# A change to a kernel

A Trainium2 kernel in raw Bass. Each change is traced through the code before it is run; then its result is given, and at the end why.

## The inputs

From the reference program:

~~~python
D_MODEL = 1024
BATCH = 1
SEQ = 512
DEPTH = 1
MIX_WIDTH = D_MODEL
HEAD_DIM = 64
ATT_WIDTH = MIX_WIDTH // 2
ATT_HEADS = ATT_WIDTH // HEAD_DIM
IDX_HEADS = 4
IDX_DIM = HEAD_DIM
TOPK_MAX = 256
Q_BLOCK = 128
ROPE_THETA = 10000.0
INDEXER_SCALE = (IDX_HEADS ** -0.5) * (IDX_DIM ** -0.5)
SSD_WIDTH = MIX_WIDTH - ATT_WIDTH
SSD_HEAD_DIM = 64
SSD_HEADS = SSD_WIDTH // SSD_HEAD_DIM
SSD_GROUPS = 2
D_STATE = 64
CONV_WIDTH = 4
CONV_CH = SSD_WIDTH + 2 * SSD_GROUPS * D_STATE
CHUNK = 128
N_GROUPS_MOE = 4
EXPERTS_PER_GROUP = 4
N_EXPERTS = N_GROUPS_MOE * EXPERTS_PER_GROUP
TOP_K_IN_GROUP = 2
EXPERT_FF = 256
ALPHA = (2 * DEPTH) ** 0.25
BETA = (8 * DEPTH) ** -0.25
LN_EPS = 1e-5
IN_SPLIT_SIZES = (ATT_WIDTH, HEAD_DIM, HEAD_DIM, IDX_HEADS * IDX_DIM, IDX_DIM, IDX_HEADS, SSD_WIDTH, CONV_CH, SSD_HEADS)
IN_WIDTH = sum(IN_SPLIT_SIZES)
IN_SPLIT_POINTS = tuple(int(v) for v in np.cumsum(IN_SPLIT_SIZES)[:-1])
DEPTH_2 = 2
MEM_LEN = 256
RNN_WIDTH = D_MODEL
def setup_inputs(seed=0):
    out = dict(first_inputs(seed))
    for name, value in second_inputs(seed + 1).items():
        if name != "x":
            out[name + "_2"] = value
    return out
def setup_inputs(seed=0):
    import zlib
    import numpy as np
    out = dict(_drawn_inputs(seed))
    spreads = {}
    factors = {'conv_b': 5.777,
     'b_route_group': 18.599,
     'b_route_expert': 8.0,
     'conv_b_2': 6.6,
     'b_rg_2': 200.0,
     'b_ig_2': 64.0,
     'sinks_2': 24.508}
    for name, (base, spread) in spreads.items():
        noise = np.random.default_rng([zlib.crc32(name.encode()), seed]).standard_normal(out[name].shape)
        drawn = base * np.exp(spread * noise) if base else spread * noise
        out[name] = jnp.asarray(drawn.astype(out[name].dtype))
    for name, factor in factors.items():
        out[name] = (out[name] * factor).astype(out[name].dtype)
    return out
~~~

## The kernel

This version passes the check below. Parts that the changes do not touch are left out, as marked.

~~~python
from collections import Counter
from contextlib import ExitStack
import numpy as np
import concourse.bass as bass
from concourse import mybir
ALU = mybir.AluOpType
ACT = mybir.ActivationFunctionType
F32 = mybir.dt.float32
F32R = mybir.dt.float32r
I32 = mybir.dt.int32
AX = mybir.AxisListType
P = 128
T = 512
NT = T // P
D = 1024
KD = D // P
HD = 64
# ... lines 18 to 20 left out
A_HEADS, I_HEADS, TOPK = 8, 4, 128
# ... lines 22 to 24 left out
IDX_SCALE = (I_HEADS ** -0.5) * (HD ** -0.5)
Q0, KV0, IQ0, IK0, Z0, XBC0, DT0 = 0, 512, 640, 896, 964, 1476, 2244
LAYERS, MEM = 2, 256
# ... lines 28 to 31 left out
SLAB, RING = 1024, 3
TAIL = 3
N_IN, N_FIRST = 19, 27
# ... lines 35 to 88 left out
    rot1, rot2, dup, swap = (np.zeros((P, P), np.float32) for _ in range(4))
# ... lines 90 to 99 left out
        dup[d, m] = 1.0
# ... lines 101 to 117 left out
    turned = (np.arange(P) % HD < 16)[:, None]
# ... lines 119 to 121 left out
def build(nc, A, out):
    KB = 1024
    top = [(nc.sbuf_base + 63) // 64 * 64]
    def place(name, shape, dtype=F32, offset=None):
        size = 4 * int(np.prod(shape[1:]))
        if offset is None:
            offset, top[0] = top[0], (top[0] + size + 63) // 64 * 64
        else:
            offset = arena + int(offset * KB)
        return nc.alloc_sbuf_tensor_at(name, shape, dtype, offset=offset)
    ring_at = top[0]
    w_raw = place("w_raw", [P, RING, SLAB])
    w_hi = place("w_hi", [P, RING, SLAB], F32R)
# ... lines 135 to 138 left out
    x_hi = place("x_hi", [P, KD, T], F32R)
    x_lo = place("x_lo", [P, KD, T], F32R)
# ... lines 141 to 159 left out
    iw = place("iw", [P, NT, I_HEADS])
# ... lines 161 to 178 left out
    consts = {}
    at = 0
    for name, width in CONSTS:
        consts[name] = const[:, at:at + width]
        at += width
    ident = consts["ident"]
    ps = nc.alloc_psum_tensor("ps", [P, 8, 512], F32)
    pf = place("pf", [P, 14, T], F32, 0)
    zt = place("zt", [P, NT, 512], F32, 30)
    mb = place("mb", [P, NT, T], F32, 38)
    sc1 = place("sc1", [P, 2, 2, T], F32, 46)
    pt1 = place("pt1", [P, 2, 2, T], F32, 54)
    ot1 = place("ot1", [P, NT, D], F32, 62)
    vt1 = place("vt1", [P, NT, HD], F32, 78)
    ix = place("ix", [P, 4, T], F32, 46)
    rl = place("rl", [P, 4, T], F32, 54)
    ones = place("ones", [P, T], F32, 62)
    kz = place("kz", [P, T], F32, 79)
    iz = place("iz", [P, T], F32, 83)
    cz = place("cz", [P, 2, T], F32, 56)
    narrow_f = place("narrow_f", [20, T], F32, 64)
# ... lines 200 to 218 left out
    early = (x_at - arena) / KB
# ... lines 220 to 222 left out
    ehd = place("ehd", [P, 2, 256], F32, early + 10.0625)
    eh = place("eh", [P, 2, 256], F32R, early + 12.0625)
    el = place("el", [P, 2, 256], F32R, 87)
    ysum = place("ysum", [P, NT, D], F32, early)
# ... lines 227 to 233 stand in the diff
    kv_tail = [place(f"kv_tail{i}", [P, SLAB], F32, 4 * i) for i in range(6)]
    kv_stage = [place(f"kv_stage{i}", [P, T], F32, early + 2 * i) for i in range(4)]
# ... lines 236 to 242 left out
        return kv_front[f - 20] if f < 22 else kv_beside if f < 26 else kv_tail[f - 26]
    def kv_staged(u):
# ... lines 245 to 251 stand in the diff
    ys = nc.dram_tensor("ys", (BLOCKS * P, D), F32, kind="Internal").ap()
    qf = place("qf", [P, 8, T], F32, 0)
# ... lines 254 to 289 left out
    UNITS1 = [(i, p) for i in range(NT) for p in range(A_HEADS // 2)]
    UNITS2 = [(i, p) for p in range(Q_HEADS2 // 2) for i in range(NT)]
    UNITS3 = [(i, p) for i in range(NT) for p in range(X_HEADS // 2)]
    def width1(unit):
        return (unit[0] + 1) * P
    def width2(unit):
        return 2 * P if unit[0] else P
    def width3(unit):
# ... lines 298 to 305 stand in the diff
        s = {name: sem(name) for name in PHASE_SEMS}
        nums = sorted(v.num for v in s.values())
        assert nums == list(range(nums[0], nums[0] + len(nums)))
        phase_range = range(nums[0], nums[-1] + 1)
        raw_landed = [sem(f"raw_landed{i}") for i in range(RING)]
# ... lines 311 to 318 left out
        mem_landed, mem_turned, mem_copied = sem("mem_landed"), sem("mem_turned"), sem("mem_copied")
        kv_landed = [sem(f"kv_landed{i}") for i in range(KV_LANDINGS)]
        kv_half, kv_full, kv_out = sem("kv_half"), sem("kv_full"), sem("kv_out")
# ... lines 322 to 327 left out
            def at(self, more):
                return self.n + more
# ... lines 330 to 332 left out
            def at(self, name, more):
                return self.n[name] + more
# ... lines 335 to 339 left out
        def f_pair(v, c0, width=256):
            for h in range(2):
                yield v[:, 4 * h:4 * h + 4, c0:c0 + width]
        def rows_of(v, ks_, c0=0):
            for k in ks_:
# ... lines 345 to 351 stand in the diff
            yield w[:, :, DT0:DT0 + 8]
            for h in range(4):
                yield w[:, 2 * h:2 * h + 2, Z0:Z0 + 512]
# ... lines 355 to 384 left out
        def _(sync):
            slab = Count()
            def load(src):
                slot = slab.n % RING
                if slab.n >= RING:
                    sync.wait_ge(lo_done, slab.at(1 - RING))
                k, n = src.shape[1], src.shape[2]
                sync.dma_start(w_raw[:, slot, :k * n].rearrange("p (k n) -> p k n", k=k), src)\
                    .then_inc(raw_landed[slot], 16)
                slab.n += 1
            def load_kv(f):
                l, r = f // KV_UNITS, f % KV_UNITS
                sync.dma_start(kv_slab(f)[:, :].rearrange("p (k n) -> p k n", k=KD),
                               view(A["ckv_w_2"][l])[:, :, P * r:P * r + P]).then_inc(kv_landed[f % KV_LANDINGS], 16)
# ... lines 399 to 407 stand in the diff
                        load_kv(f)
                load(src)
# ... lines 410 to 474 left out
        def _(pool):
# ... lines 476 to 501 left out
        def _(pe):
# ... lines 503 to 506 left out
            def mm(o, a, b, first=True, last=True, inc=None):
                ins = pe.matmul(o, a, b, start=first, stop=last)
                if inc is not None:
                    assert not used_later[0]
                    ins.then_inc(s[inc], 1)
                elif used_later[0]:
                    ins.then_inc(slab_used, 1)
                    used_later[0] = False
                return ins
            def flip(o, a, inc=None):
                n = a.shape[0]
                ins = pe.transpose(o, a, ident[:n, :n])
                if inc is not None:
                    assert not used_later[0]
                    ins.then_inc(s[inc], 1)
                elif used_later[0]:
                    ins.then_inc(slab_used, 1)
                    used_later[0] = False
            def flush():
                if used_later[0]:
                    pe.drain().then_inc(slab_used, 1)
                    used_later[0] = False
            def barrier():
                flush()
                pe.drain().then_inc(arrived, 1)
                pe.wait_ge(go[phase.n % 2], 1)
                pe.drain()
                phase.n += 1
                done.n.clear()
# ... lines 536 to 543 left out
            def three_t(o, xh, xl, wh, wl, first, last, inc=None):
                mm(o, xh, wh, first, False)
                mm(o, xh, wl, False, False)
                return mm(o, xl, wh, False, last, inc)
            def pair_f(banks, xh, xl, width=256, nt=T, inc="products", follow=False, ready=None):
                if follow:
                    order = ((0, 0), (0, 1), (1, 0), (1, 1), (0, 2), (1, 2), (0, 3), (1, 3))
                else:
                    order = tuple((c, kk) for c in range(2) for kk in range(4))
                for h in range(2):
                    slot = take()
                    for c, kk in order:
                        m = (P, width - P)[c]
                        k, col, end = 4 * h + kk, kk * width + c * P, kk == 3
                        if follow and c == 0:
                            pe.wait_ge(s["lo_ready"], done.at("lo_ready", k + 1))
                        if ready is not None and c == 0:
                            ready(k)
                        ins = three(ps[:m, banks[c], 0:nt], w_hi[:, slot, col:col + m], w_lo[:, slot, col:col + m],
                                    xh[:, k, 0:nt], xl[:, k, 0:nt], k == 0, k == 7,
                                    inc if (h == 1 and end) else None)
                        if h == 0 and (c, kk) == order[-1]:
                            ins.then_inc(slab_used, 1)
                used_later[0] = True
            def rows_t(xh, xl, n, norm=True, tiles=(0, 1, 2, 3), ready=None):
                def part(t, k, slot, half):
                    tk, wk = slice(t * P, t * P + P), slice(512 * half, 512 * half + 512)
                    inc = None
                    if k == n - 1:
                        inc = "products" if half else "last_half" if (norm and t == NT - 1) else None
# ... lines 574 to 581 left out
                for k in range(single):
                    slot = take()
# ... lines 584 to 600 left out
            def narrow(bank, width, follow=False):
                slot = take()
                for k in range(KD):
                    col = k * width
                    if follow:
                        pe.wait_ge(s["lo_ready"], k + 1)
                    three(ps[:, bank, :], w_hi[:, slot, col:col + P], w_lo[:, slot, col:col + P], x_hi[:, k, :],
                          x_lo[:, k, :], k == 0, k == KD - 1, "narrow_products" if k == KD - 1 else None)
                used_later[0] = True
            def narrow_to_tokens(bank, width):
                pe.wait_ge(s["narrow_copied"], 1)
                for t in range(NT):
# ... lines 613 to 618 stand in the diff
                for t in range(1 if u % 8 < 4 else 2):
                    for k in range(KD):
                        x, w = mem_t[k // 4][:, k % 4, :], raw[:, k * P:k * P + P]
                        if u % 8 < 4:
                            o, a, b = bank[:, MEM * half:MEM * half + MEM], w, x
                        else:
# ... lines 625 to 636 stand in the diff
            def to_features(src, tiles=NT, second=None):
                for k in range(KD):
                    if second is not None and k == KD // 2:
# ... lines 640 to 643 left out
            def normed_to_features(banks_in_use=True):
# ... lines 645 to 647 left out
                early = range(2 * (NT - 1))
# ... lines 649 to 655 left out
                pe.wait_ge(s["last_normalised"], done.at("last_normalised", 1))
                turn_tile(NT - 1, early, "transposed")
# ... lines 658 to 664 stand in the diff
                        return
                    if u >= 2:
                        pe.wait_ge(s["scores_read"], done.at("scores_read", u - 1))
                    scores_of(u, units[u])
                def transposes(u):
                    n = width(units[u]) // P
                    pe.wait_ge(s["probs"], done.at("probs", 2 * u + 2))
                    for h in range(2):
# ... lines 673 to 675 left out
                        for j in range(n):
                            flip(transposed_bank(u, h, by_head)[:, j * P:j * P + P], sc[:, u % 2, h, j * P:j * P + P],
                                 "probs_t" if (j == n - 1 and (by_head or h == 1)) else None)
# ... lines 679 to 779 stand in the diff
            barrier()
            for c in range(NT):
                tk = slice(c * P, c * P + P)
                for g in range(S_GROUPS):
# ... lines 784 to 787 left out
                    for h in range(4):
                        col = c * 8 + g * 4 + h
                        mm(ps[:, 2 + g, h * P:h * P + P], dt_a[:, col:col + 1].broadcast_to([P, P]), consts["tri"],
                           inc="cb_products" if h == 3 else None)
# ... lines 792 to 797 left out
                if c == 2:
                    pe.wait_ge(kv_out, 7)
                kv(12 + c)
                for g in range(S_GROUPS):
                    pe.wait_ge(s["decayed"], 2 * c + g + 1)
                    for h in range(4):
                        q = (g * 4 + h) * HD
                        mm(ps[:, 4, q:q + HD], lm[:, g, h, :], xdt[:, c, q:q + HD],
                           inc="chunk_products" if (h == 3 and g == 1) else None)
            pe.wait_ge(kv_out, 8)
            kv(16)
            kv(17)
            barrier()
# ... lines 811 to 814 left out
            barrier()
# ... lines 816 to 840 left out
            def choose_first_gates():
                pe.wait_ge(s["slots_ready"], 1)
                pe.wait_ge(kv_out, 11)
# ... lines 844 to 875 left out
            def down(u):
# ... lines 877 to 881 left out
                for k in range(2):
                    fk = slice(k * P, k * P + P)
                    for half in range(2):
                        wk = slice(k * SLAB + 512 * half, k * SLAB + 512 * half + 512)
# ... lines 886 to 921 left out
            for l in range(LAYERS):
                n0 = slab.n
                normed_to_features(banks_in_use=l > 0)
                def small(n, bank):
                    if n >= 3:
                        pe.wait_ge(s["banks_read"], done.at("banks_read", n - 2 if n < 9 else n - 1))
                    return ps[:, bank, :]
                def turn(n, bank, source, evacuated):
                    bank = small(n, bank)
                    pe.wait_ge(s["evacuated"], done.at("evacuated", evacuated))
                    mm(bank, consts["rot2"], source, inc="small_products")
# ... lines 933 to 1109 left out
                pe.wait_ge(s["values_read"], done.at("values_read", n))
# ... lines 1111 to 1119 left out
                for half, (c0, n) in enumerate(FF_HALVES):
# ... lines 1121 to 1134 left out
                    def hidden_for(k, t):
                        if k == 0 and t in tiles[::2]:
                            pe.wait_ge(s["hidden"], done.at("hidden", 2 * pairs - (2 if t == tiles[0] else 0)))
                        if t in (0, tiles[0]):
                            pe.wait_ge(s["hidden_lo"], done.at("hidden_lo", c0 + k + 1))
# ... lines 1140 to 1144 left out
        def _(act):
            slab, phase, done = Count(), Count(), Tally()
            links = [0]
            def link(ins):
                links[0] += 1
                ins.then_inc(s["act_link"], 1)
                act.wait_ge(s["act_link"], links[0])
            def barrier():
                act.drain().then_inc(arrived, 1)
                act.wait_ge(go[phase.n % 2], 1)
                act.drain()
                phase.n += 1
                links[0] = 0
                done.n.clear()
            def split(count):
                for _ in range(count):
                    n = slab.n
                    act.wait_ge(raw_landed[n % RING], 16 * (n // RING + 1))
                    if n >= RING:
                        act.wait_ge(slab_used, slab.at(1 - RING))
                    act.activation(w_hi[:, n % RING, :], w_raw[:, n % RING, :], ACT.Copy).then_inc(hi_done, 1)
                    slab.n += 1
            def load(*pairs):
                for dst, src in pairs:
                    act.dma_start(dst, src).then_inc(s["params_landed"], 16)
            def high_parts(hi, nt=T, affine=None):
                for k in range(KD):
                    act.wait_ge(s["transposed"], done.at("transposed", k + 1))
                    if affine is None:
                        act.activation(hi[:, k, 0:nt], ps[:, k, 0:nt], ACT.Copy).then_inc(s["hi_ready"], 1)
                        continue
# ... lines 1176 to 1182 stand in the diff
                    if u >= 4:
                        act.wait_ge(s["values_read"], done.at("values_read", u - 3))
                    for h in range(2):
                        act.activation(sc[:, u % 2, h, 0:w], sc[:, u % 2, h, 0:w], ACT.Exp,
                                       bias=nmax[:, u % 4, h:h + 1], accum_out=den[:, u % 4, h:h + 1])\
                           .then_inc(s["probs"], 1)
                exps(0)
# ... lines 1190 to 1197 stand in the diff
                    if by_head:
                        for h in range(2):
# ... lines 1200 to 1205 stand in the diff
                        act.activation(pt[:, u % 2, :, 0:w], src[:, :, 0:w], ACT.Copy)\
                           .then_inc(s["probs_t_copied"], 1)
            def softplus(e, x, log, u):
                act.wait_ge(s["sp_in"], done.at("sp_in", 1))
                act.activation(e, x, ACT.Exp, scale=-1.0).then_inc(s["sp_exp"], 1)
                act.wait_ge(s["sp_sum"], done.at("sp_sum", 1))
                act.activation(log, u, ACT.Ln).then_inc(s["sp_log"], 1)
            def kv_store(u):
                act.wait_ge(kv_full, u + 1)
                if u >= 4:
                    act.wait_ge(kv_stored[u % 4], 16 * (u // 4))
                if u == 12:
                    act.wait_ge(kv_stored[11 % 4], 16 * (11 // 4 + 1))
                act.activation(kv_staged(u)[:, :], ps[:, KV_BANK[u], :], ACT.Copy).then_inc(kv_out, 1)
                act.wait_ge(kv_out, u + 1)
                act.dma_start(kvs[u // 8, u % 8], kv_staged(u)[:, :]).then_inc(kv_stored[u % 4], 16)
# ... lines 1222 to 1241 left out
            def norm_high_parts():
                high_parts(x_hi, affine=lambda k: (gain_f[:, 0, k:k + 1], gain_f[:, 1, k:k + 1]))
            act.dma_start(const[:, 0:P], A["tables"][:, 0:P]).then_inc(first_landed, 16)
# ... lines 1245 to 1269 stand in the diff
                    act.wait_ge(s["scores"], 4 * (i - 1) + h + 1)
# ... lines 1271 to 1296 stand in the diff
                 (head_in[:, 0, :], A["dt_bias"][0].partition_broadcast(P)),
# ... lines 1298 to 1304 stand in the diff
            for c in range(6):
                act.activation(xc1[:, c, :], pf[:, 8 + c, :], ACT.Identity, scale=taps[:, 3, c:c + 1],
                               bias=tap_bias[:, c:c + 1]).then_inc(s["taps0"], 1)
            act.activation(head_in[:, 3, :], head_in[:, 1, :], ACT.Exp).then_inc(s["gate_exp"], 1)
            softplus(sp[:, 2, :], sp[:, 1, :], sp[:, 4, :], sp[:, 3, :])
# ... lines 1310 to 1318 stand in the diff
                               ACT.Copy).then_inc(s["tokens_x"], 1)
            act.wait_ge(s["transposed"], 5)
            act.activation(bt1[:, :, :], ps[:, 4, :].rearrange("p (t n) -> p t n", t=NT), ACT.Copy)
# ... lines 1322 to 1327 left out
            barrier()
# ... lines 1329 to 1340 left out
            barrier()
            high_parts(oh1, affine=lambda k: (1.0, 0.0) if k < 4 else (norm_w[:, k - 4:k - 3], 0.0))
            kv_store(9)
            barrier()
# ... lines 1345 to 1354 left out
            def pair_high(n):
# ... lines 1356 to 1358 left out
                act.activation(pair_h[:, n % SPLITS, :], pair_raw[n % RAWS][:, :], ACT.Copy).then_inc(pair_hi, 1)
# ... lines 1360 to 1386 left out
            act.activation(xblk[:, 0, D:ROW], ps[:, 7, 0:PER_GROUP], ACT.Copy).then_inc(s["first_gates_copied"], 1)
            for step in range(1, UNITS + 1):
# ... lines 1389 to 1392 left out
                act.activation(esg[:, u % 2, :], ps[:, u % 2, 0:256], ACT.Silu).then_inc(s["silu_unit"], 1)
# ... lines 1394 to 1415 left out
            for l in range(LAYERS):
# ... lines 1417 to 1583 left out
                units = len(UNITS3)
# ... lines 1585 to 1595 left out
                for half, (c0, n) in enumerate(FF_HALVES):
                    for p in range(n // 2):
# ... lines 1598 to 1605 left out
                        for c in range(2):
                            act.wait_ge(s["hidden"], done.at("hidden", 2 * pairs + c + 1))
                            act.activation(fh[:, 2 * p + c, :], fhd[:, c, :], ACT.Copy).then_inc(s["hidden_hi"], 1)
# ... lines 1609 to 1621 left out
        def _(dve):
            phase, done = Count(), Tally()
            links = [0]
            def link(ins):
                links[0] += 1
                ins.then_inc(s["dve_link"], 1)
                dve.wait_ge(s["dve_link"], links[0])
            def barrier():
                dve.wait_ge(arrived, 2)
                dve.drain()
                dve.sem_clear(phase_range)
                dve.sem_clear(arrived)
                dve.sem_clear(go[1 - phase.n % 2])
                dve.drain().then_inc(go[phase.n % 2], 1)
                phase.n += 1
                links[0] = 0
                done.n.clear()
# ... lines 1639 to 1660 left out
            def heads(v, n):
                return v.rearrange("p (h n) -> p h n", h=n)
            def wide(v, n):
                return v.unsqueeze(2).broadcast_to([v.shape[0], v.shape[1], n])
            def attention(units, width, sc, mask_of, scale, out_of, by_head=False):
                def front(u):
# ... lines 1667 to 1669 left out
                    if u >= 2:
                        dve.wait_ge(s["probs_t"], done.at("probs_t", 2 * (u - 1) if by_head else u - 1))
                    dst, src = sc[:, u % 2, :, 0:w], ps[:, 2 * (u % 2):2 * (u % 2) + 2, 0:w]
                    mask = mask_of(unit)
                    if mask is None:
                        dve.tensor_scalar(dst, src, scale, None, ALU.mult).then_inc(s["scores_read"], 1)
# ... lines 1676 to 1679 left out
                    dve.tensor_reduce(high, dst, AX.X, ALU.max, negate=True).then_inc(s["maxima"], 1)
                def finish(u):
                    dst, total = out_of(units[u]), den[:, u % 4, :]
# ... lines 1683 to 1689 stand in the diff
                    if u >= 3:
                        finish(u - 3)
                for u in range(len(units) - 3, len(units)):
# ... lines 1693 to 1708 left out
            def layer_norm(alpha, in_banks=True, add=None, last=False):
# ... lines 1710 to 1727 left out
                def last_half(half, ready, summed):
                    y = res[:, end, 512 * half:512 * half + 512]
                    dve.wait_ge(s[ready[0]], done.at(*ready))
                    dve.scalar_tensor_tensor(y, y, alpha, ps[:, 2 * end + half, :], ALU.mult, ALU.add).then_inc(s[summed[0]], 1)
# ... lines 1732 to 1760 left out
            def residual_gain():
# ... lines 1762 to 1766 left out
                ins.then_inc(s["gain_used"], 1)
                dve.wait_ge(s["gain_used"], done.at("gain_used", 1))
# ... lines 1769 to 1789 stand in the diff
                for h in range(I_HEADS):
                    n = 4 * (i - 1) + h + 1
                    dve.wait_ge(s["relu"], n)
# ... lines 1793 to 1795 left out
                    else:
                        dve.scalar_tensor_tensor(ix[:, i - 1, 0:w], rl[:, h, 0:w], iw[:, i, h:h + 1],
# ... lines 1798 to 1803 stand in the diff
                sc, work, eq, pre = ix[:, i - 1, 0:w], ix[:, 3, 0:w], rl[:, 0, 0:w], rl[:, 1, 0:w]
                for r in range(TOPK // 8):
                    link(dve.max(top8[:, :], sc if r == 0 else work))
# ... lines 1807 to 1817 left out
            barrier()
            attention(UNITS1, width1, sc1, lambda unit: mb[:, unit[0], 0:width1(unit)], HD ** -0.5,
                      lambda unit: heads(ot1[:, unit[0], P * unit[1]:P * unit[1] + P], 2), by_head=True)
            barrier()
# ... lines 1822 to 1860 left out
            barrier()
# ... lines 1862 to 2029 left out
                def turn(n, bank, raw, dst):
                    dve.wait_ge(s["small_products"], done.at("small_products", n))
                    dve.tensor_tensor(vbuf[:, 0, :], ps[:, bank, :], consts["sin2"], ALU.mult)\
                       .then_inc(s["banks_read"], 1)
                    link(dve.tensor_tensor(vbuf[:, 1, :], raw, consts["cos2"], ALU.mult))
                    dve.wait_ge(s["banks_read"], done.at("banks_read", n))
                    dve.tensor_tensor(dst, vbuf[:, 0, :], vbuf[:, 1, :], ALU.add).then_inc(s["turned"], 1)
                    turned[0] += 1
                    dve.wait_ge(s["turned"], done.at("turned", turned[0]))
# ... lines 2039 to 2049 left out
                dve.tensor_copy(ks[upper, 0, :], ps[upper, 6, :]).then_inc(s["banks_read"], 1)
# ... lines 2051 to 2203 left out
    data = {name: np.ascontiguousarray(inputs[name]) for name in _PLAIN}
# ... lines 2205 to 2220 left out
~~~

## The check

Each version is built for the chip and then run in the instruction-level simulator with its race detector on. The run must end, and the outputs must be finite and agree with the reference within bounds. A version can fail by a data race, a semaphore race, a deadlock, NaN or inf, wrong values, a read of memory that it has not written, or a refusal by the build. The simulator fills memory that was never written with NaN and refuses most reads of bytes that still belong to an earlier tile.

## Change 1, to the kernel above

~~~diff
--- before.py
+++ after.py
@@ -227,7 +227,7 @@
     cos1_at = const_at + 4 * sum(n for _, n in CONSTS[:[name for name, _ in CONSTS].index("cos1")])
     mem_t = [place("mem_t0", [P, KD // 2, MEM], F32, (cos1_at - arena) / KB),
              place("mem_t1", [P, KD // 2, MEM], F32, (vbuf_at - arena) / KB)]
-    mt = place("mt", [P, 2, D], F32, early)
+    mt = place("mt", [P, 2, D], F32, 66)
     kv_raw = [place(f"kv_raw{i}", [P, SLAB], F32, early + 8 + 4 * i) for i in range(6)]
     kv_front = [place(f"kv_front{i}", [P, SLAB], F32, 56 + 4 * i) for i in range(2)]
     kv_beside = place("kv_beside", [P, SLAB], F32, below + 32)
@@ -245,7 +245,8 @@
         if u < 10:
             return kv_stage[u % 4]
         return kv_stage_yb if u == 10 else kv_stage_sel if u < 13 else kv_stage_tail[u - 13]
-    KV_BANK = [4, 7, 7, 6, 7, 3, 7, 7, 7, 0, 7, 7, 7, 5, 6, 7]
+    Z_BANK = (2, 3, 6, 7)
+    KV_BANK = [7, 7, 7, 7, 7, 3, 7, 7, 7, 0, 7, 7, 7, 5, 6, 7]
     xb_h = place("xb_h", [P, 2, D], F32R, early + 16)
     xb_l = place("xb_l", [P, 2, D], F32R, early + 24)
     xs = nc.dram_tensor("xs", (BLOCKS * P, ROW), F32, kind="Internal").ap()
@@ -298,8 +299,8 @@
         return MEM
     def transposed_bank(u, h, by_head):
         return ps[:, 4 + h, :] if by_head else ps[:, 4 + u % 2, 256 * h:256 * h + 256]
-    def values_bank(u):
-        return ps[:, 6 + u % 2, :]
+    def values_bank(u, by_head=False):
+        return ps[:, 6, :] if by_head else ps[:, 6 + u % 2, :]
     with ExitStack() as ctx:
         def sem(name):
             return ctx.enter_context(nc.semaphore(name))
@@ -345,7 +346,7 @@
                 yield v[:, k:k + 1, c0:c0 + D]
         def slabs_first():
             w = view(A["w_in"][0])
-            for c0, n in ((Q0, 256), (Q0 + 256, 256), (KV0, 256), (IQ0 + 128, 196)):
+            for c0, n in ((KV0, 256), (IQ0 + 128, 196), (Q0, 256), (Q0 + 256, 256)):
                 yield from f_pair(w, c0, n)
             for c0 in (XBC0, XBC0 + 256, XBC0 + 512):
                 yield from f_pair(w, c0)
@@ -399,9 +400,10 @@
             def kv_used(f):
                 sync.wait_ge(kv_full if f % 2 else kv_half, f // 2 + 1)
             for n, src in enumerate(slabs_first()):
+                if n == N_IN - RING:
+                    sync.dma_start(mt[:, :, :], A["mem_2"][0].rearrange("(t p) d -> p t d", p=P)).then_inc(mem_landed, 16)
                 if n == N_IN + RING:
                     sync.wait_ge(slab_used, N_IN)
-                    sync.dma_start(mt[:, :, :], A["mem_2"][0].rearrange("(t p) d -> p t d", p=P)).then_inc(mem_landed, 16)
                     for f in range(20):
                         if f >= 6:
                             kv_used(f - 6)
@@ -613,6 +615,9 @@
                     flip(ps[:, bank, t * 32:t * 32 + width], narrow_f[0:width, t * P:t * P + P],
                          "narrow_products" if t == NT - 1 else None)
             def kv(f):
+                for _ in kv_steps(f):
+                    pass
+            def kv_steps(f):
                 u, half = f // 2, f % 2
                 raw, bank = kv_slab(f), ps[:, KV_BANK[u], :]
                 pe.wait_ge(kv_landed[f % KV_LANDINGS], 16 * (f // KV_LANDINGS + 1))
@@ -625,12 +630,14 @@
                             c = MEM * t + P * half
                             o, a, b = bank[:, c:c + P], x[:, t * P:t * P + P], w
                         ins = pe.matmul(o, a, b, start=k == 0, stop=k == KD - 1)
-                ins.then_inc(kv_full if half else kv_half, 1)
+                        if k == KD - 1 and t == (0 if u % 8 < 4 else 1):
+                            ins.then_inc(kv_full if half else kv_half, 1)
+                        yield
             def turn_memory():
                 pe.wait_ge(mem_landed, 16)
                 for k in range(KD):
                     for t in range(2):
-                        ins = pe.transpose(ps[:, 4 + k // 2, (k % 2) * MEM + t * P:(k % 2) * MEM + t * P + P],
+                        ins = pe.transpose(ps[:, (0, 1, 4, 5)[k // 2], (k % 2) * MEM + t * P:(k % 2) * MEM + t * P + P],
                                            mt[:, t, k * P:k * P + P], ident[:, :])
                     if k % 4 == 3:
                         ins.then_inc(mem_turned, 1)
@@ -658,7 +665,7 @@
                 for t in range(NT):
                     turn_tile(t, range(early.stop, KD), "transposed" if t == NT - 1 else None)
                 done.passed(**NORM)
-            def attention(units, width, sc, pt, scores_of, values_of, by_head=False, beside=None, before_values=None):
+            def attention(units, width, sc, pt, scores_of, values_of, by_head=False, beside=None):
                 last = len(units) - 1
                 def scores(u):
                     if u > last:
@@ -679,101 +686,127 @@
                 def values(u):
                     n = width(units[u]) // P
                     pe.wait_ge(s["probs_t_copied"], done.at("probs_t_copied", 2 * (u + 1) if by_head else u + 1))
-                    if u >= 2:
+                    if by_head and u >= 1:
+                        pe.wait_ge(s["values_read"], done.at("values_read", u))
+                    elif u >= 2:
                         pe.wait_ge(s["values_read"], done.at("values_read", u - 1))
                     for h in range(2):
                         for j in range(n):
                             v = values_of(units[u], h, j)
                             dv = v.shape[-1]
-                            mm(values_bank(u)[:, h * dv:h * dv + dv], pt[:, u % 2, h, j * P:j * P + P], v,
+                            mm(values_bank(u, by_head)[:, h * dv:h * dv + dv], pt[:, u % 2, h, j * P:j * P + P], v,
                                j == 0, j == n - 1, "values" if (h == 1 and j == n - 1) else None)
                 scores(0)
                 scores(1)
-                if beside is not None:
-                    beside()
                 for u in range(last + 1):
                     transposes(u)
                     scores(u + 2)
+                    if beside is not None:
+                        beside(u)
                     if u >= 1:
-                        if u == 2 and before_values is not None:
-                            before_values()
                         values(u - 1)
                 values(last)
             pe.wait_ge(x_landed[0], 16)
             pe.wait_ge(first_landed, 16)
             to_features(res, second=x_landed[1])
-            barrier()
-            for p in range(4):
-                pair_f((2 * p, 2 * p + 1), x_hi, x_lo, 196 if p == 3 else 256)
-            barrier()
-            for j, c in enumerate((0, 1, 2, 3, 5, 6)):
-                mm(ps[:, j, :], consts["rot1"], pf[:, c, :], inc="products")
-            mm(ps[:, 6, :], consts["dup"], pf[:, 4, :], inc="products")
-            mm(ps[:, 7, :], consts["duprot"], pf[:, 4, :], inc="products")
-            pe.wait_ge(s["banks_read"], 1)
-            mm(ps[:, 0, :], consts["dup"][:68, :], pf[:68, 7, :], inc="products")
-            pe.wait_ge(s["banks_read"], 2)
-            mm(ps[:, 1, :], consts["duprot"][:68, :], pf[:68, 7, :], inc="products")
-            pe.wait_ge(s["banks_read"], 3)
-            for t in range(NT):
-                flip(ps[:, 2, t * P:t * P + P], pf[:, 4, t * P:t * P + P], "products" if t == NT - 1 else None)
-            pe.wait_ge(s["banks_read"], 4)
-            for t in range(NT):
-                flip(ps[:, 3, t * P:t * P + 68], pf[:68, 7, t * P:t * P + P], "products" if t == NT - 1 else None)
-            barrier()
-            for i in range(1, NT):
+            pair_f((0, 1), x_hi, x_lo, follow=True)
+            pair_f((2, 3), x_hi, x_lo, 196)
+            pair_f((4, 5), x_hi, x_lo)
+            flush()
+            def small(bank, table, src):
+                n = src.shape[0]
+                mm(ps[:, bank, :], consts[table][:n, :], src, inc="small_products")
+            def small_to_tokens(bank, n, src):
+                for t in range(NT):
+                    flip(ps[:, bank, t * P:t * P + n], src[:, t * P:t * P + P], "small_products" if t == NT - 1 else None)
+            def turned(n):
+                pe.wait_ge(s["turned"], n)
+            def evacuated(n):
+                pe.wait_ge(s["evacuated"], n)
+            def index_scores(i):
                 for h in range(I_HEADS):
                     if i >= 2 and h % 2 == 0:
                         pe.wait_ge(s["relu"], 4 * (i - 2) + h + 2)
                     mm(ps[:, h, 0:(i + 1) * P], pf[rows_of_head(h), 5 + h // 2, i * P:i * P + P],
                        iz[rows_of_head(h), 0:(i + 1) * P], inc="scores")
+            pe.wait_ge(start, 16)
+            evacuated(4)
+            small(0, "rot1", pf[:, 5, :])
+            small(1, "rot1", pf[:, 6, :])
+            small(2, "dup", pf[:68, 7, :])
+            small(3, "duprot", pf[:68, 7, :])
+            small_to_tokens(6, 68, pf[:68, 7, :])
+            small(7, "dup", pf[:, 4, :])
+            evacuated(6)
+            pair_f((4, 5), x_hi, x_lo)
+            flush()
+            turned(3)
+            index_scores(1)
+            evacuated(7)
+            small(6, "duprot", pf[:, 4, :])
+            index_scores(2)
+            evacuated(9)
+            small(4, "rot1", pf[:, 0, :])
+            small(5, "rot1", pf[:, 1, :])
+            index_scores(3)
+            pe.wait_ge(s["relu"], 4 * (NT - 2) + 2)
+            pair_f((0, 1), x_hi, x_lo)
+            flush()
+            turned(4)
+            small(6, "rot1", pf[:, 2, :])
+            small(7, "rot1", pf[:, 3, :])
             pe.wait_ge(s["relu"], 4 * (NT - 1))
-            for p in range(3):
-                pair_f((2 * p, 2 * p + 1), x_hi, x_lo)
-            narrow(6, 8)
-            pe.wait_ge(s["evacuated"], 4)
+            pair_f((2, 3), x_hi, x_lo)
+            flush()
+            turned(5)
+            small_to_tokens(4, P, pf[:, 4, :])
+            evacuated(11)
+            pair_f((0, 1), x_hi, x_lo)
+            turned(6)
+            narrow(5, 8)
+            evacuated(13)
+            turned(8)
             for j in range(4):
                 slot = take()
                 for t in range(NT):
                     for kk in range(2):
                         k, tk, wk = 2 * j + kk, slice(t * P, t * P + P), slice(kk * 512, kk * 512 + 512)
-                        ins = three_t(ps[:, t, :], x_hi[:, k, tk], x_lo[:, k, tk], w_hi[:, slot, wk],
+                        ins = three_t(ps[:, Z_BANK[t], :], x_hi[:, k, tk], x_lo[:, k, tk], w_hi[:, slot, wk],
                                       w_lo[:, slot, wk], k == 0, k == 7, "products" if k == 7 else None)
                 if j < 3:
                     ins.then_inc(slab_used, 1)
             pe.drain().then_inc(slab_used, 1)
-            narrow_to_tokens(7, 8)
-            pe.wait_ge(s["evacuated"], 6)
+            evacuated(14)
+            narrow_to_tokens(4, 8)
+            evacuated(16)
             pe.wait_ge(s["narrow_copied"], 2)
             turn_memory()
+            barrier()
             pe.wait_ge(mem_copied, 2)
-            kv(0)
-            kv(1)
-            kv(2)
-            barrier()
+            beside = (f for f in range(2 * A_HEADS // 2) for _ in kv_steps(f))
+            def memory_beside(u):
+                if u and u % 4 == 0:
+                    pe.wait_ge(kv_out, u // 4)
+                for _ in range(4):
+                    next(beside)
             def scores1(u, unit):
                 i, p = unit
                 for h in range(2):
                     mm(ps[:, 2 * (u % 2) + h, 0:width1(unit)], pf[rows_of_head(h), p, i * P:i * P + P],
                        kz[rows_of_head(h), 0:width1(unit)], inc="scores" if h == 1 else None)
             attention(UNITS1, width1, sc1, pt1, scores1, lambda unit, h, j: vt1[:, j, :], by_head=True,
-                      beside=lambda: kv(3), before_values=lambda: pe.wait_ge(kv_out, 2))
+                      beside=memory_beside)
             barrier()
-            kv(4)
-            kv(5)
-            kv(6)
-            kv(7)
-            pe.wait_ge(kv_out, 3)
+            pe.wait_ge(kv_out, 4)
             kv(8)
+            kv(9)
             for c in range(5):
                 pe.wait_ge(s["activated"], c + 1)
                 for t in range(NT):
                     flip(ps[:, c, t * P:t * P + P], xc1[:, c, t * P:t * P + P], "transposed" if t == NT - 1 else None)
             pe.wait_ge(s["sp_done"], 1)
-            pe.wait_ge(kv_out, 4)
             mm(ps[:, 5, 0:32], consts["tri"], dt_a[:, :])
             mm(ps[:, 6, 0:32], consts["one"], dt_a[:, :], inc="cumulated")
-            kv(9)
             pe.wait_ge(s["tokens_x"], 4)
             kv(10)
             kv(11)
@@ -1176,7 +1209,7 @@
                     g, b = affine(k)
                     act.activation(hi[:, k, 0:nt], ps[:, k, 0:nt], ACT.Identity, scale=g, bias=b).then_inc(s["hi_ready"], 1)
                 done.passed(transposed=KD)
-            def attention(units, width, sc, pt, by_head=False, beside=None):
+            def attention(units, width, sc, pt, by_head=False):
                 def exps(u):
                     w = width(units[u])
                     act.wait_ge(s["maxima"], done.at("maxima", u + 1))
@@ -1190,8 +1223,6 @@
                 for u, unit in enumerate(units):
                     if u + 1 < len(units):
                         exps(u + 1)
-                    if u == 0 and beside is not None:
-                        beside()
                     w = width(unit)
                     if u >= 2:
                         act.wait_ge(s["values"], done.at("values", u - 1))
@@ -1200,6 +1231,8 @@
                             act.wait_ge(s["probs_t"], done.at("probs_t", 2 * u + h + 1))
                             act.activation(pt[:, u % 2, h, 0:w], transposed_bank(u, h, True)[:, 0:w], ACT.Copy)\
                                .then_inc(s["probs_t_copied"], 1)
+                        if u % 4 == 3:
+                            kv_store(u // 4)
                     else:
                         act.wait_ge(s["probs_t"], done.at("probs_t", u + 1))
                         src = ps[:, 4 + u % 2, :].rearrange("p (h n) -> p h n", h=2)
@@ -1245,25 +1278,29 @@
             x = A["x"][0].rearrange("(t p) d -> p t d", p=P)
             for h in range(2):
                 act.dma_start(res[:, :, 512 * h:512 * h + 512], x[:, :, 512 * h:512 * h + 512]).then_inc(x_landed[h], 16)
+            split(2)
+            high_parts(x_hi)
+            split(RING - 2)
             act.dma_start(const[:, P:NCONST], A["tables"][:, P:NCONST]).then_inc(start, 16)
-            high_parts(x_hi)
-            split(RING)
-            act.wait_ge(start, 16)
-            barrier()
-            for j in range(8):
-                m = 68 if j == 7 else P
-                act.wait_ge(s["products"], j + 1)
-                act.activation(pf[:m, j, :], ps[:m, j, :], ACT.Copy).then_inc(s["evacuated"], 1)
-                if j % 2:
-                    split(2)
-            barrier()
-            act.wait_ge(s["products"], 11)
-            tv = ps[:, 2, :].rearrange("p (t n) -> p t n", t=NT)
-            act.activation(vt1[:, :, :], tv[:, :, HD:2 * HD], ACT.Copy)
-            act.wait_ge(s["products"], 12)
-            tw = ps[:, 3, :].rearrange("p (t n) -> p t n", t=NT)
-            act.activation(iw[:, :, :], tw[:, :, 64:68], ACT.Copy, scale=IDX_SCALE)
-            barrier()
+            def features(n, c, bank):
+                act.wait_ge(s["products"], n)
+                m = 68 if c == 7 else P
+                act.activation(pf[:m, c, :], ps[:m, bank, :], ACT.Copy).then_inc(s["evacuated"], 1)
+            features(1, 4, 0)
+            features(2, 5, 1)
+            split(2)
+            features(3, 6, 2)
+            features(4, 7, 3)
+            split(2)
+            features(5, 0, 4)
+            features(6, 1, 5)
+            split(2)
+            act.wait_ge(s["small_products"], 5)
+            tw = ps[:, 6, :].rearrange("p (t n) -> p t n", t=NT)
+            act.activation(iw[:, :, :], tw[:, :, 64:68], ACT.Copy, scale=IDX_SCALE).then_inc(s["evacuated"], 1)
+            features(7, 2, 4)
+            features(8, 3, 5)
+            split(2)
             for i in range(1, NT):
                 w = (i + 1) * P
                 for h in range(I_HEADS):
@@ -1271,26 +1308,33 @@
                     if i >= 2:
                         act.wait_ge(s["relu_used"], 4 * (i - 2) + h + 1)
                     act.activation(rl[:, h, 0:w], ps[:, h, 0:w], ACT.Relu).then_inc(s["relu"], 1)
-            for j in range(6):
-                act.wait_ge(s["products"], j + 1)
-                act.activation(pf[:, 8 + j, :], ps[:, j, :], ACT.Copy).then_inc(s["evacuated"], 1)
-                if j % 2:
-                    split(2)
+            features(9, 8, 0)
+            features(10, 9, 1)
+            split(2)
+            features(11, 10, 2)
+            features(12, 11, 3)
+            split(2)
+            act.wait_ge(s["small_products"], 12)
+            tv = ps[:, 4, :].rearrange("p (t n) -> p t n", t=NT)
+            act.activation(vt1[:, :, :], tv[:, :, HD:2 * HD], ACT.Copy).then_inc(s["evacuated"], 1)
+            features(13, 12, 0)
+            features(14, 13, 1)
+            split(2)
             act.wait_ge(s["narrow_products"], 1)
-            act.activation(narrow_f[0:8, :], ps[0:8, 6, :], ACT.Copy).then_inc(s["narrow_copied"], 1)
+            act.activation(narrow_f[0:8, :], ps[0:8, 5, :], ACT.Copy).then_inc(s["narrow_copied"], 1)
             split(4)
             for t in range(NT):
-                act.wait_ge(s["products"], 6 + t + 1)
-                act.activation(zt[:, t, :], ps[:, t, :], ACT.Silu)
+                act.wait_ge(s["products"], 14 + t + 1)
+                act.activation(zt[:, t, :], ps[:, Z_BANK[t], :], ACT.Silu)
             act.wait_ge(s["narrow_products"], 2)
             act.activation(dt_raw[:, :].rearrange("p (t n) -> p t n", t=NT),
-                           ps[:, 7, 0:P].rearrange("p (t n) -> p t n", t=NT)[:, :, 0:8], ACT.Copy)\
+                           ps[:, 4, 0:P].rearrange("p (t n) -> p t n", t=NT)[:, :, 0:8], ACT.Copy)\
                .then_inc(s["narrow_copied"], 1)
+            act.wait_ge(s["turned"], 8)
             for h in range(2):
                 act.wait_ge(mem_turned, h + 1)
-                act.activation(mem_t[h][:, :, :], ps[:, 4 + 2 * h:6 + 2 * h, :].rearrange("p b (k n) -> p (b k) n", k=2), ACT.Copy)\
+                act.activation(mem_t[h][:, :, :], ps[:, 4 * h:4 * h + 2, :].rearrange("p b (k n) -> p (b k) n", k=2), ACT.Copy)\
                    .then_inc(mem_copied, 1)
-            kv_store(0)
             barrier()
             load((taps[:, :, 0:6], per_feature("conv_w", 0)),
                  (tap_bias[:, 0:6], per_feature("conv_b", 0)),
@@ -1298,7 +1342,7 @@
                  (head_in[:, 1, :], A["a_log"][0].partition_broadcast(P)),
                  (head_in[:, 2, :], A["d_skip"][0].partition_broadcast(P)),
                  (norm_w[:, :], per_feature("ssd_norm_w", 0)))
-            attention(UNITS1, width1, sc1, pt1, by_head=True, beside=lambda: kv_store(1))
+            attention(UNITS1, width1, sc1, pt1, by_head=True)
             act.wait_ge(s["params_landed"], 16 * 6)
             split(1)
             barrier()
@@ -1310,9 +1354,6 @@
             for c in range(6):
                 act.wait_ge(s["convolved"], c + 1)
                 act.activation(xc1[:, c, :], xc1[:, c, :], ACT.Silu).then_inc(s["activated"], 1)
-                if c == 2:
-                    kv_store(2)
-            kv_store(3)
             for c in range(4):
                 act.wait_ge(s["transposed"], c + 1)
                 act.activation(xt1[:, :, c * P:c * P + P], ps[:, c, :].rearrange("p (t n) -> p t n", t=NT),
@@ -1683,7 +1724,7 @@
                     dv = dst.shape[2]
                     dve.wait_ge(s["values"], done.at("values", u + 1))
                     link(dve.reciprocal(rden[:, u % 4, :], total))
-                    dve.tensor_tensor(dst, heads(values_bank(u)[:, 0:2 * dv], 2),
+                    dve.tensor_tensor(dst, heads(values_bank(u, by_head)[:, 0:2 * dv], 2),
                                       wide(rden[:, u % 4, :], dv), ALU.mult).then_inc(s["values_read"], 1)
                 for u in range(len(units)):
                     front(u)
@@ -1769,21 +1810,20 @@
                 done.passed(gain_used=1)
             dve.memset(gain[:, :, :], 0.0).then_inc(blanked, 1)
             low_parts(x_hi, x_lo, from_banks())
-            barrier()
-            barrier()
             cos, sin = consts["cos1"], consts["sin1"]
-            for j, c in enumerate((0, 1, 2, 3, 5, 6)):
-                dve.wait_ge(s["products"], j + 1)
-                dve.tensor_tensor(rl[:, 0, :], ps[:, j, :], sin, ALU.mult).then_inc(s["banks_read"], 1)
-                link(dve.tensor_tensor(rl[:, 1, :], pf[:, c, :], cos, ALU.mult))
-                dve.wait_ge(s["banks_read"], j + 1)
-                link(dve.tensor_tensor(pf[:, c, :], rl[:, 0, :], rl[:, 1, :], ALU.add))
-            for c, plain, turned, ready in ((4, 6, 7, 11), (7, 0, 1, 12)):
-                dve.wait_ge(s["products"], ready)
-                link(dve.tensor_tensor(rl[:, 0, :], ps[:, turned, :], sin, ALU.mult))
-                link(dve.tensor_tensor(rl[:, 1, :], ps[:, plain, :], cos, ALU.mult))
-                link(dve.tensor_tensor((kz if c == 4 else iz)[:, :], rl[:, 0, :], rl[:, 1, :], ALU.add))
-            barrier()
+            turns = [0]
+            def turn(n, bank, plain, dst):
+                dve.wait_ge(s["small_products"], n)
+                link(dve.tensor_tensor(rl[:, 0, :], ps[:, bank, :], sin, ALU.mult))
+                link(dve.tensor_tensor(rl[:, 1, :], plain, cos, ALU.mult))
+                dve.tensor_tensor(dst, rl[:, 0, :], rl[:, 1, :], ALU.add).then_inc(s["turned"], 1)
+                turns[0] += 1
+                dve.wait_ge(s["turned"], turns[0])
+            dve.wait_ge(start, 16)
+            turn(1, 0, pf[:, 5, :], pf[:, 5, :])
+            turn(2, 1, pf[:, 6, :], pf[:, 6, :])
+            turn(4, 3, ps[:, 2, :], iz[:, :])
+            dve.wait_ge(s["evacuated"], 7)
             link(dve.memset(ones[:, :], 1.0))
             for i in range(1, NT):
                 w = (i + 1) * P
@@ -1798,6 +1838,9 @@
                                                  ix[:, i - 1, 0:w], ALU.mult, ALU.add).then_inc(s["relu_used"], 1)
                     dve.wait_ge(s["relu_used"], n)
                 link(dve.tensor_tensor(ix[:, i - 1, w - P:w], ix[:, i - 1, w - P:w], consts["cmask"], ALU.add))
+            turn(7, 6, ps[:, 7, :], kz[:, :])
+            for c in range(4):
+                turn(8 + c, 4 + c, pf[:, c, :], pf[:, c, :])
             link(dve.tensor_copy(mb[:, 0, 0:P], consts["cmask"]))
             for i in range(1, NT):
                 w = (i + 1) * P
~~~

### Trace

1. Hunks in order.
- `mt` moves from `early` to arena offset 66 KiB.
- `Z_BANK = (2, 3, 6, 7)` is new, and `KV_BANK[0]` and `[3]` become 7.
- `values_bank` gives bank 6 alone when `by_head`.
- `slabs_first` yields KV, index, Q, Q.
- The `mem_2` load moves from n = 22 to n = 16.
- `kv` becomes the generator `kv_steps`, and its increment sits on the last matmul.
- `turn_memory` writes banks 0, 1, 4, 5.
- PE attention calls `beside(u)` per unit and waits `values_read` more tightly.
- The first PE phases merge into one; three barriers go, and ACT and DVE follow with `features` and `turn`.
- `kv_store(0..3)` moves into ACT attention. DVE's `finish` takes the new bank.

2. Barriers: do the engines still agree? PE loses three (after `to_features`, the pairs and the small products). ACT loses three and DVE loses three. DVE waits `arrived` at 2, which PE and ACT supply, so phase parity stays equal.

3. Slab order. KV0 (512..767) gives chunks 4 and 5. IQ0+128 = 768, width 196, gives chunks 6 and 7 (68 rows). Q gives 0..3 and XBC gives 8..13. ACT's `features(1,4,0)`, `(2,5,1)`, `(3,6,2)`, `(4,7,3)`, `(5,0,4)`, `(6,1,5)`, `(7,2,4)`, `(8,3,5)`, then 8..13 in banks 0,1,2,3,0,1, match the PE calls. Slabs: 14 + 1 + 4 = 19 = `N_IN`.

4. Can `split` deadlock? Totals on ACT are 2, 3, 5, 7, 9, 11, 13, 15, 17, 21, and slab n needs `slab_used` n-2.
- n=4 needs 2, given by the first matmul of pair two, on slab 2, already split.
- n=6 needs 4, given by pair three's first matmul, on slab 4.
- n=8 needs 6, n=10 needs 8, n=12 needs 10: each comes from a `flush()` before PE's next dependence on ACT.
- n=14 needs 12, the flush after pair (2,3).
- n=16 needs 14, from `narrow`'s first matmul on slab 14, after `turned(6)`.
- n=20 needs 18, from z with j = 2.

The total 21 equals the old 3+8+6+4. No cycle.

5. Is an `assert not used_later[0]` hit? Every `small` or `index_scores` group follows a `flush()`, or follows matmuls with the flag already cleared. `narrow` and z begin with a matmul without `inc`, which clears it. The token flips before the last pair find it clear.

6. Start without a barrier. Pair one uses `follow=True`: it waits `lo_ready` k+1 before each k. Bank 1 is first written after `lo_ready` 2, so its transposed data is already read. The pair ends past 8, freeing all banks and `x_lo`. ACT no longer waits `start`, but neither its `features` nor its early copies read the later constants; PE and DVE wait `start` themselves.

7. Banks in the merged phase.
- `evacuated(4)` frees 0..3 for small products 1..4; 6 and 7 take products 5 and 6.
- `evacuated(6)` frees 4, 5 for Q256.
- `turned(3)` frees 0..3 for `index_scores(1)`, and also orders ACT's relu writes of `rl` behind DVE's reads.
- `evacuated(7)` is the `iw` copy of bank 6, then `duprot` is product 7.
- `evacuated(9)` covers chunks 2 and 3, freeing 4 and 5 for products 8 and 9.
- Relu 10 frees 0, 1, and relu 12 frees 2, 3.
- `turned(4)` is the `kz` turn that reads 6 and 7, so products 10 and 11 are safe.
- `turned(5)` frees 4 for product 12; `evacuated(11)` frees 0 and 1; `turned(6)` frees 5 for `narrow`.
- `evacuated(13)` and `turned(8)` free 2, 3, 6, 7 for z.
- `evacuated(14)` is `vt1`, then `narrow_to_tokens(4, 8)`.
- `evacuated(16)` and `narrow_copied` 2 free 0, 1, 4, 5 for `turn_memory`.

Counts agree: `evacuated` is 6 + `iw` + 2 + 4 + `vt1` + 2 = 16, and z products are 15..18 against `14 + t + 1`.

8. DVE turns: does a plain input race with its evacuation? `turn(1, 0, pf[:, 5, :], ...)` waits product 1, issued after PE's `evacuated(4)`. `turn(8 + c, ...)` comes after `evacuated(9)`. In-place writes of `pf` follow the rot product that read them. `turn(4, 3, ps[:, 2, :], iz)` reads two banks in separate instructions, so no instruction has two PSUM inputs. `rl` is rewritten at turn 7 only after the last `relu_used` wait.

9. Who needs `iw`? DVE waits `evacuated` 7 before the index sums. ACT reaches that copy before its relu loop, and PE sends product 5 before needing it. No cycle.

10. `mt` at 66..74 KiB. Printed neighbours: `rl` 54..62, `ones` 62..64, `narrow_f` 64..66, `vt1` 78..79, `kz` 79..81. `ot1` 62..78 overlaps but is written only past the barrier that follows `turn_memory`. Left-out placements cannot be checked. `mem_t0` covers 4 KiB from `cos1`; ACT now holds `act.wait_ge(s["turned"], 8)`, after DVE's last use of cos and sin.

11. Copy of the memory: h=0 reads banks 0..1, h=1 reads 4..5, matching `(0, 1, 4, 5)[k // 2]`. PE waits `mem_copied` 2 after the barrier, before any kv.

12. Generator count. `range(2 * A_HEADS // 2)` = range(8); u is 0..3, so each f has 8 steps, 64 in all. Sixteen units take 4 each: 64, so no `StopIteration`. Units 0..3 cover f = 0, 1; `kv_full` rises in `beside(3)`, and unit 4 waits `kv_out` 1. Unit 12 waits 3; unit 15 finishes `kv_full` 4. The increment precedes the yield. Halves share bank 7 in disjoint columns and the first group is closed before the second starts, so clearing bits harms nothing, by the PSUM page of the Trainium skill.

13. Attention deadlock? `values(u)` waits `values_read` u, that is finish(u-1), in DVE iteration u+2. Its front(u+2) needs scores(u+2), issued in PE iteration u, and `probs_t` 2(u+1), from transposes(u). Both precede values(u). Last trip: values(15) needs finish(14), which needs values(14), already sent. ACT's `kv_store(0)` at u=3 waits `beside(3)`, which follows `scores(5)`, needing only front(3). Closed.

14. Banks there: scores 0..3, transposes 4, 5, values 6, kv 7: disjoint. DVE `finish` passes `by_head` too, so it reads bank 6.

15. Staging and loads. `kv_stage` 0..3 lies at `early`..+8, where x parts are dead after `slab_used` 19. Sync loads f≥6 behind `kv_used(f - 6)`. ACT's `split(1)` in attention needs only slab 21, loaded before the kv block.

16. After attention, PE waits `kv_out` 4 before `kv(8)` into bank 7 and before bank 6 is reused. `kv(9)` moves earlier into its other half. `kv_store(4)` is in left-out lines and is not judged.

17. Weighing: no printed line leaves a hazard. The riskiest new access is the memory transpose copied over cos1/sin1, closed by `act.wait_ge(s["turned"], 8)`; next is single bank 6, closed by the `values_read` wait on u. The remaining doubt is the left-out placements around 66..74 KiB. The forecast is that the version should pass.

Verdict before the run: it passes the check (chance of passing: 83 in 100).

### Result

The version read memory that it had not written, or went out of bounds.

~~~text
RuntimeError: Attempt to read data for sbuf tensor w_raw_49 (id: 6) accessed memory that's partially uninitialized
~~~

## Trying a fix

The message says that a read of `w_raw` covers bytes that nothing has written. `split` reads the whole slot, `w_raw[:, n % RING, :]`, which is 1024 columns, but `load` writes only `k * n`. With width 196 that is 4 * 196 = 784, so 240 columns stay untouched. The old order loaded Q slabs 0 to 2 at 4 * 256 = 1024 each and filled all three slots before any narrow slab. The new tuple in `slabs_first` puts the pair of width 196 at slabs 2 and 3, so slot 2 gets its first load with a gap, and `split(RING - 2)` reads it. Slab 3 reuses slot 0, already full; the `DT0` slab 14 reuses slot 2. A repair has to fill slot 2 on its first load. Loading 256 columns from `IQ0 + 128` does so and keeps the new order; `pair_f` must then step by 256. Narrowing only `split` would leave gaps in `w_hi`.

~~~diff
--- before.py
+++ after.py
@@ -347,5 +347,5 @@
         def slabs_first():
             w = view(A["w_in"][0])
-            for c0, n in ((KV0, 256), (IQ0 + 128, 196), (Q0, 256), (Q0 + 256, 256)):
+            for c0, n in ((KV0, 256), (IQ0 + 128, 256), (Q0, 256), (Q0 + 256, 256)):
                 yield from f_pair(w, c0, n)
             for c0 in (XBC0, XBC0 + 256, XBC0 + 512):
@@ -711,5 +711,5 @@
             to_features(res, second=x_landed[1])
             pair_f((0, 1), x_hi, x_lo, follow=True)
-            pair_f((2, 3), x_hi, x_lo, 196)
+            pair_f((2, 3), x_hi, x_lo)
             pair_f((4, 5), x_hi, x_lo)
             flush()
~~~

All three slots now receive 1024 columns on their first load. The columns 768 to 1023 lie inside `w_in`, and both sides use width 256. The 60 extra products fall in rows 68 to 127 of bank 3; `features(4, 7, 3)` still copies 68 rows, and the bank is free by then. Slab and semaphore counts are unchanged. The larger risk is a fault hidden behind this early one, perhaps a left-out placement around `mt`. The version should pass. Chance of passing: 80 in 100.

The patched version passed the check.

The run confirms that a full first load of slot 2 ends the refusal and that no further fault shows in this check; it was not run on a chip. The patch cures the read of unwritten bytes and adds no order. It keeps the merged phase and gives up the narrow load: 60 more columns per k, from `Z0` on, are loaded and multiplied, and their products are dropped. No other printed slab needs mending. Filling slot 2 by its first load was not the only possible repair, as the try put it: a write to its last 240 columns, ordered before the copy, would also have covered the read.

## Why change 1 failed

The rule is the stated check's: no read of memory that the version has not written. A copy of a whole slot therefore needs every column of that slot to have been written before, by the latest load or by an earlier write. Before the change the narrow pair came as slabs 6 and 7, in slots 0 and 1, whose tails slabs 3 and 4 had filled.

On a chip the tail would be copied but not used: with width 196 the matmuls end at column 3 * 196 + 128 + 68 = 784. By the code only the checker objects.

The trace in hindsight. Step 3 went wrong by omission. It listed the new order and "chunks 6 and 7 (68 rows)", but checked only which chunk lands in which bank and that the slab count is 19. Step 4 then ran `split` with semaphore values alone, as if a landed load always left the whole slot written.

What would have shown it is a table of slab, slot, columns loaded and columns read, drawn up from `SLAB, RING = 1024, 3`, `slot = slab.n % RING` and the load's `:k * n`, and looked at for the first user of each slot.

Step 17's "no printed line leaves a hazard" was therefore false, and its doubt about placements near 66..74 KiB pointed elsewhere. The totals recounted from the printed code, 21 slabs on ACT in step 4 and 16 `evacuated` in step 7, do hold.

To carry over. When a change reorders loads of different widths through a ring of slots, compare the columns written with the columns read on each slot's first use: a full-slot copy is covered only if the latest load and the earlier writes to that slot together reach every column.
